# Software pipelining of the first phase: next pair's normalisation and recurrence preparation issued inside the current pair's tiles, rope loads split out

A Trainium2 kernel in raw Bass for eight cores, reviewed for correctness before it was run.

## The reference

~~~python
import math
import jax, jax.numpy as jnp
from jax import lax
import numpy as np
D_MODEL = 1024
BATCH = 8
SEQ = 8192
DEPTH = 1
N_META = 16
BLOCK = 128
PAD = BLOCK - N_META
HG_HEADS = 4
HG_K = 128
HG_V = 128
HG_KW = HG_HEADS * HG_K
HG_VW = HG_HEADS * HG_V
SUB = 16
ATT_HEADS = 8
ATT_KV_HEADS = 2
HEAD_DIM = 64
ATT_QW = ATT_HEADS * HEAD_DIM
ATT_KVW = ATT_KV_HEADS * HEAD_DIM
WINDOW = 128
ROPE_THETA = 10000.0
N_BRANCH = 2
D_FF = ((-(-8 * D_MODEL // 3) + 255) // 256) * 256
EPS = 1e-5
ALPHA = (2.0 * DEPTH) ** 0.25
BETA = (8.0 * DEPTH) ** -0.25
SPLIT_SIZES = (HG_KW, HG_KW, HG_VW, HG_VW, ATT_QW, ATT_KVW, ATT_KVW, N_BRANCH * D_MODEL)
IN_W = sum(SPLIT_SIZES)
kernel_name = "hgrn2_swa_sink_hybrid_deepnorm"
def layer_norm(x, g, b):
    xf = x.astype(jnp.float32)
    mu = jnp.mean(xf, axis=-1, keepdims=True)
    var = jnp.mean(jnp.square(xf - mu), axis=-1, keepdims=True)
    y = (xf - mu) * lax.rsqrt(var + EPS) * g.astype(jnp.float32) + b.astype(jnp.float32)
    return y.astype(x.dtype)
def rope(x, pos):
    half = HEAD_DIM // 2
    inv = ROPE_THETA ** (-jnp.arange(half, dtype=jnp.float32) / half)
    ang = pos.astype(jnp.float32)[:, None] * inv[None, :]
    cos = jnp.cos(ang)[None, :, None, :]
    sin = jnp.sin(ang)[None, :, None, :]
    xf = x.astype(jnp.float32)
    x1, x2 = xf[..., :half], xf[..., half:]
    return jnp.concatenate([x1 * cos - x2 * sin, x2 * cos + x1 * sin], axis=-1).astype(x.dtype)
def hgrn2_chunk(state, inp):
    q, k, v, log_f = inp
    B, H, C, K = q.shape
    V = v.shape[-1]
    n = C // SUB
    b = jnp.cumsum(log_f, axis=2)
    b_last = b[:, :, -1]
    o_inter = jnp.einsum('bhck,bhkv->bhcv', q * jnp.exp(b), state)
    qs = q.reshape(B, H, n, SUB, K)
    ks = k.reshape(B, H, n, SUB, K)
    vs = v.reshape(B, H, n, SUB, V)
    bs = b.reshape(B, H, n, SUB, K)
    tri = jnp.tril(jnp.ones((SUB, SUB), dtype=bool))[:, :, None]
    diff = bs[:, :, :, :, None, :] - bs[:, :, :, None, :, :]
    decay = jnp.exp(jnp.where(tri, diff, -jnp.inf))
    a_diag = jnp.einsum('bhntk,bhnsk,bhntsk->bhnts', qs, ks, decay)
    o_diag = jnp.einsum('bhnts,bhnsv->bhntv', a_diag, vs)
    b_ref = jnp.concatenate([jnp.zeros_like(bs[:, :, :1, 0]), bs[:, :, :-1, -1]], axis=2)
    q_off = qs * jnp.exp(bs - b_ref[:, :, :, None])
    earlier = (jnp.arange(C) // SUB)[None, :] < jnp.arange(n)[:, None]
    k_off = k[:, :, None] * jnp.exp(jnp.where(earlier[:, :, None],
                                              b_ref[:, :, :, None] - b[:, :, None], -jnp.inf))
    a_off = jnp.einsum('bhntk,bhnsk->bhnts', q_off, k_off)
    o_off = jnp.einsum('bhnts,bhsv->bhntv', a_off, v)
    o = o_inter + (o_diag + o_off).reshape(B, H, C, V)
    new_state = state * jnp.exp(b_last)[..., None] + jnp.einsum(
        'bhck,bhcv->bhkv', k * jnp.exp(b_last[:, :, None] - b), v)
    return new_state, o
def hgrn2_mixer(q_raw, f_raw, i_raw, g_raw, lower_bound, norm_g, valid):
    B, P, _ = q_raw.shape
    N = P // BLOCK
    f32 = jnp.float32
    q = jax.nn.silu(q_raw.astype(f32))
    fg = lower_bound + (1.0 - lower_bound) * jax.nn.sigmoid(f_raw.astype(f32))
    m = valid[None, :, None]
    log_f = jnp.where(m, jnp.log(fg), 0.0)
    k = jnp.where(m, 1.0 - fg, 0.0)
    v = i_raw.astype(f32)
    def to_chunks(t, dh):
        return t.reshape(B, N, BLOCK, HG_HEADS, dh).transpose(1, 0, 3, 2, 4)
    xs = (to_chunks(q, HG_K), to_chunks(k, HG_K), to_chunks(v, HG_V), to_chunks(log_f, HG_K))
    s0 = jnp.zeros((B, HG_HEADS, HG_K, HG_V), f32)
    _, o = lax.scan(hgrn2_chunk, s0, xs)
    o = o.transpose(1, 0, 3, 2, 4).reshape(B, P, HG_HEADS, HG_V)
    o = o * lax.rsqrt(jnp.mean(o * o, axis=-1, keepdims=True) + EPS) * norm_g.astype(f32)
    gate = jax.nn.silu(g_raw.astype(f32)).reshape(B, P, HG_HEADS, HG_V)
    return (o * gate).reshape(B, P, HG_VW).astype(q_raw.dtype)
def swa_sink_attention(q_raw, k_raw, v_raw, sinks, pos):
    B, P, _ = q_raw.shape
    NB = P // BLOCK
    G = ATT_HEADS // ATT_KV_HEADS
    f32 = jnp.float32
    q = rope(q_raw.reshape(B, P, ATT_HEADS, HEAD_DIM), pos).astype(f32)
    k = rope(k_raw.reshape(B, P, ATT_KV_HEADS, HEAD_DIM), pos).astype(f32)
    v = v_raw.reshape(B, P, ATT_KV_HEADS, HEAD_DIM).astype(f32)
    scale = HEAD_DIM ** -0.5
    qb = q.reshape(B, NB, BLOCK, ATT_KV_HEADS, G, HEAD_DIM)
    kb = k.reshape(B, NB, BLOCK, ATT_KV_HEADS, HEAD_DIM)
    vb = v.reshape(B, NB, BLOCK, ATT_KV_HEADS, HEAD_DIM)
    shift = lambda t: jnp.pad(t, ((0, 0), (1, 0), (0, 0), (0, 0), (0, 0)))[:, :-1]
    k_band = jnp.concatenate([shift(kb), kb], axis=2)
    v_band = jnp.concatenate([shift(vb), vb], axis=2)
    k_meta = k[:, PAD:BLOCK]
    v_meta = v[:, PAD:BLOCK]
    pos_b = pos.reshape(NB, BLOCK)
    pos_prev = jnp.concatenate([jnp.full((1, BLOCK), -1, pos.dtype), pos_b[:-1]], axis=0)
    key_pos = jnp.concatenate([pos_prev, pos_b], axis=1)[:, None, :]
    meta_pos = pos[PAD:BLOCK][None, None, :]
    qp = pos_b[:, :, None]
    band_ok = (key_pos >= N_META) & (key_pos <= qp) & (qp - key_pos < WINDOW)
    meta_ok = meta_pos <= qp
    neg = jnp.finfo(f32).min
    s_band = jnp.einsum('bnqhgd,bnkhd->bnhgqk', qb, k_band) * scale
    s_meta = jnp.einsum('bnqhgd,bmhd->bnhgqm', qb, k_meta) * scale
    s_band = jnp.where(band_ok[None, :, None, None], s_band, neg)
    s_meta = jnp.where(meta_ok[None, :, None, None], s_meta, neg)
    sink = jnp.broadcast_to(sinks.astype(f32).reshape(ATT_KV_HEADS, G)[None, None, :, :, None, None],
                            s_meta.shape[:-1] + (1,))
    p = jax.nn.softmax(jnp.concatenate([s_meta, s_band, sink], axis=-1), axis=-1)
    p_meta = p[..., :N_META]
    p_band = p[..., N_META:N_META + 2 * BLOCK]
    o = (jnp.einsum('bnhgqm,bmhd->bnqhgd', p_meta, v_meta)
         + jnp.einsum('bnhgqk,bnkhd->bnqhgd', p_band, v_band))
    return o.reshape(B, P, ATT_QW).astype(q_raw.dtype)
def setup_inputs(seed: int = 0) -> dict:
    key = jax.random.key(seed)
    ks = jax.random.split(key, 18)
    f32 = jnp.float32
    nrm = lambda k, shape, s: jax.random.normal(k, shape, f32) * s
    return {
        "x": nrm(ks[0], (BATCH, SEQ, D_MODEL), 1.0),
        "meta_tokens": nrm(ks[1], (N_META, D_MODEL), 1.0),
        "ln_emb_g": 1.0 + nrm(ks[2], (D_MODEL,), 0.02),
        "ln_emb_b": nrm(ks[3], (D_MODEL,), 0.02),
        "w_in": nrm(ks[4], (DEPTH, D_MODEL, IN_W), D_MODEL ** -0.5),
        "hg_lower_bounds": nrm(ks[5], (DEPTH + 1, HG_KW), 0.1),
        "hg_norm_g": 1.0 + nrm(ks[6], (DEPTH, HG_V), 0.02),
        "attn_sinks": nrm(ks[7], (DEPTH, ATT_HEADS), 0.5),
        "w_branch_hg": nrm(ks[8], (DEPTH, HG_VW, D_MODEL), HG_VW ** -0.5),
        "w_branch_attn": nrm(ks[9], (DEPTH, ATT_QW, D_MODEL), ATT_QW ** -0.5),
        "w_out": nrm(ks[10], (DEPTH, D_MODEL, D_MODEL), BETA * D_MODEL ** -0.5),
        "ln1_g": 1.0 + nrm(ks[11], (DEPTH, D_MODEL), 0.02),
        "ln1_b": nrm(ks[12], (DEPTH, D_MODEL), 0.02),
        "w_ffn_in": nrm(ks[13], (DEPTH, D_MODEL, 2 * D_FF), D_MODEL ** -0.5),
        "w_ffn_out": nrm(ks[14], (DEPTH, D_FF, D_MODEL), BETA * D_FF ** -0.5),
        "ln2_g": 1.0 + nrm(ks[15], (DEPTH, D_MODEL), 0.02),
        "ln2_b": nrm(ks[16], (DEPTH, D_MODEL), 0.02),
    }
def reference(x, meta_tokens, ln_emb_g, ln_emb_b, w_in, hg_lower_bounds, hg_norm_g, attn_sinks,
              w_branch_hg, w_branch_attn, w_out, ln1_g, ln1_b, w_ffn_in, w_ffn_out, ln2_g, ln2_b):
    B, S, D = x.shape
    P = S + BLOCK
    meta = jnp.broadcast_to(meta_tokens.astype(x.dtype)[None], (B, N_META, D))
    h = layer_norm(jnp.concatenate([meta, x], axis=1), ln_emb_g, ln_emb_b)
    h = jnp.pad(h, ((0, 0), (PAD, 0), (0, 0)))
    pos = jnp.arange(P, dtype=jnp.int32) - PAD
    valid = pos >= 0
    lbs = jnp.cumsum(jax.nn.softmax(hg_lower_bounds.astype(jnp.float32), axis=0), axis=0)
    split_idx = [sum(SPLIT_SIZES[:i + 1]) for i in range(len(SPLIT_SIZES) - 1)]
    for l in range(DEPTH):
        proj = h @ w_in[l]
        hq, hf, hi, hg, aq, ak, av, gates = jnp.split(proj, split_idx, axis=-1)
        y_hg = hgrn2_mixer(hq, hf, hi, hg, lbs[l], hg_norm_g[l], valid) @ w_branch_hg[l]
        y_att = swa_sink_attention(aq, ak, av, attn_sinks[l], pos) @ w_branch_attn[l]
        g_hg, g_att = jnp.split(jax.nn.sigmoid(gates), N_BRANCH, axis=-1)
        mix = (g_hg * y_hg + g_att * y_att) @ w_out[l]
        h = layer_norm(ALPHA * h + mix, ln1_g[l], ln1_b[l])
        a, u = jnp.split(h @ w_ffn_in[l], 2, axis=-1)
        h = layer_norm(ALPHA * h + (jax.nn.silu(a) * u) @ w_ffn_out[l], ln2_g[l], ln2_b[l])
    return h[:, BLOCK:]
~~~

## The kernel before

This version passed the check below.

Parts that the change does not touch are left out, as marked.

~~~python
import math
from contextlib import ExitStack
import numpy as np
import concourse.bass as bass
import concourse.mybir as mybir
from concourse.bass_utils import run_bass_kernel_spmd
F32 = mybir.dt.float32
BF16 = mybir.dt.bfloat16
AF = mybir.ActivationFunctionType
ALU = mybir.AluOpType
AX = mybir.AxisListType
D = 1024
SEQ = 8192
NTILES = SEQ // 128 + 1
N_META = 16
PAD = 112
IN_W = 4864
WA = 2816
D_FF = 2816
NJ = D_FF // 128
EPS = 1e-5
ALPHA = 2.0 ** 0.25
NCORES = 8
DMA_SCRATCH = 4096
BASE = 4224
TOP = 229344
# ... lines 27 to 42 left out
class Op:
    __slots__ = ("eng", "fn", "deps", "idx", "milestone", "semval", "dma", "dmacount", "reads", "writes",
                 "cost", "part", "left", "after", "ready", "banks", "kb", "tab", "port")
    def __init__(self, eng, fn, dma, reads, writes):
        self.eng = eng
# ... lines 48 to 55 left out
COST = {"pe": 1.73, "act": 0.6, "dve": 0.69, "pool": 0.8, "sp": 0.33}
HOP = 0.15
LAND = 2.0
RATE = {"sp": 250.0, "pool": 190.0}
RING = 2
SPARE = 2
TABLES = ("et", "el", "st")
SWITCH = 1.28
def arrange(ops, slots):
    bufs = {}
    for n, o in enumerate(ops):
        o.idx = n
        o.deps = {}
# ... lines 69 to 84 left out
        o.deps.pop(id(o), None)
        o.left = len(o.deps)
        o.after = []
        o.ready = 0.0
        o.banks = []
        for b in list(o.reads) + list(o.writes):
            if isinstance(b, Bank) and b not in o.banks:
                o.banks.append(b)
                b.left += 1
# ... lines 94 to 96 left out
    for o in ops:
        if o.banks:
            parts[o.part] = parts.get(o.part, 0) + 1
    free = [0.0] * 8
    held = [False] * 8
# ... lines 102 to 109 left out
    out = []
    while len(out) < len(ops):
        oldest = min(parts) if parts else 0
        pick = None
        for e in Sched.ENGS:
            for o in ready[e]:
                at = max(clock[e], o.ready)
                if o.port:
                    at = max(at, port)
                if o.dma is not None and e == "pool":
                    at = max(at, landed[e][-RING])
                need = sum(1 for b in o.banks if b.i is None)
                if need:
                    idle = sorted(free[i] for i in range(8) if not held[i])
                    if len(idle) < need + (0 if o.part == oldest else SPARE):
                        continue
                    at = max(at, idle[need - 1])
                if o.tab is not None and o.tab not in table:
                    at += SWITCH
                key = (at, 0, o.idx)
# ... lines 130 to 134 left out
        for b in o.banks:
            if b.i is None:
                b.i = min((i for i in range(8) if not held[i]), key=lambda i: free[i])
                held[b.i] = True
        if o.tab is not None and o.tab not in table:
            table = [k for k in TABLES if o.tab in k][-1 if o.tab == "e" and table == "st" else 0]
        end = at + o.cost
        clock[e] = end
# ... lines 143 to 159 left out
        if o.banks:
            parts[o.part] -= 1
            if not parts[o.part]:
                del parts[o.part]
    for b in bufs.values():
        b.w = None
# ... lines 166 to 171 left out
class Sched:
    ENGS = ("pe", "act", "dve", "pool", "sp")
    def __init__(self):
        self.ops = []
        self.part = 0
        self.placed = []
        self.dma_counts = {}
    def op(self, eng, fn, reads=(), writes=(), dma=None, cost=None, kb=256, tab=None, port=None):
        o = Op(eng, fn, dma, reads, writes)
        o.kb = kb
        o.tab = tab
        o.port = (eng == "pool" and dma is None) if port is None else port
        o.cost = COST[eng] if cost is None else cost
        o.part = self.part
        for b in list(o.reads) + list(o.writes):
            if b.hi and not b.met:
                b.met = True
                for old in self.placed:
                    if old.phase < b.phase and old.met and old.lo < b.hi and b.lo < old.hi:
                        if old not in o.writes:
                            o.writes.append(old)
        self.ops.append(o)
        return o
    def resolve(self):
        self.dma_counts = {}
        for o in self.ops:
# ... lines 198 to 202 left out
            for b in writes:
                if b.w is not None and id(b.w) not in o.deps:
                    o.deps[id(b.w)] = (b.w, "WAW")
                for r in b.r:
# ... lines 207 to 220 left out
    def finalize(self):
# ... lines 222 to 257 left out
        for o in self.ops:
            if o.dma is None and o.milestone:
                cnt[o.eng] += 1
                o.semval = cnt[o.eng]
    def emit(self, nc, block, sems, dma_sems):
        engobj = {"pe": "tensor", "act": "scalar", "dve": "vector", "pool": "gpsimd", "sp": "sync"}
        for eng in self.ENGS:
            myops = [o for o in self.ops if o.eng == eng]
# ... lines 266 to 302 left out
def build(NT=NTILES):
    nc = bass.Bass("TRN2", target_bir_lowering=False, dynamic_dma_scratch_size=DMA_SCRATCH)
    NOUT = (NT - 1) * 128
    def din(name, shape, dt=F32):
        return nc.dram_tensor(name, list(shape), dt, kind="ExternalInput").ap()
# ... lines 308 to 324 left out
    ln2_b = din("ln2_b", [1, D])
    rope_t = din("rope_t", [NTILES * 128, 128])
    cmat = din("cmat", [128, 640])
    out = nc.dram_tensor("y_out", [NOUT, D], F32, kind="ExternalOutput").ap()
    h_d = nc.dram_tensor("h_scr", [NTILES * 128, D], F32, kind="Internal").ap()
    hT_d = nc.dram_tensor("hT_scr", [NTILES, 128, 2048], BF16, kind="Internal").ap()
    oa_d = nc.dram_tensor("oa_scr", [NTILES * 128, D], BF16, kind="Internal").ap()
    h1_d = nc.dram_tensor("h1_scr", [NTILES * 128, D], F32, kind="Internal").ap()
    h1b_d = nc.dram_tensor("h1b_scr", [NTILES * 128, D], BF16, kind="Internal").ap()
    es = ExitStack()
    with es:
        sems = {e: es.enter_context(nc.semaphore("s_" + e)) for e in Sched.ENGS}
        ps = es.enter_context(nc.psum_tensor("ps", [128, 8, 512], F32))
        block = es.enter_context(nc.Block())
        SLOTS = [Buf("bank%d" % i) for i in range(8)]
        S = Sched()
# ... lines 341 to 344 left out
        K = 1024
        R_MID = (BASE, BASE + 64 * K)
        R_A = (BASE + 64 * K, TOP)
        R_B = (BASE + 64 * K, BASE + 147 * K)
        R_F = (BASE + 147 * K, TOP)
        RM = Region(nc, S, BASE, BASE + 64 * K, 0)
# ... lines 351 to 357 left out
        RA = Region(nc, S, R_A[0], R_A[1], 0)
        WBLK = [(512, 512), (1024, 512), (2560, 256), (0, 512), (1536, 512), (2048, 512)]
# ... lines 360 to 366 left out
        for i in range(2):
            t_, b_ = RA.one("hT_%d" % i, [128, 8, 256], BF16)
            hT.append(t_)
            BhT.append([b_, RA.buf("hT_%d_1" % i)])
        rt, Brt = RA.many("rt", [128, 128], F32, 3)
        Gemb, BG = RA.one("Gemb", [128, D], F32)
        Bemb, BB = RA.one("Bemb", [128, D], F32)
# ... lines 374 to 377 left out
        E, BE_ = RA.many("E", [128, 512], F32, 2)
# ... lines 379 to 386 left out
        T, BT = RA.one("T", [128, 4, 128], F32)
# ... lines 388 to 396 left out
        for i in range(2):
            t_, b_ = RA.one("qkr_%d" % i, [128, 640], BF16)
            qkr.append(t_)
            Bqkr.append([b_, RA.buf("qkr")])
        qkT, BqkT = RA.many("qkT", [128, 5, 128], BF16, 3)
        vaug, Bvaug = RA.many("vaug", [128, 2, 65], BF16, 4)
        kTm, BkTm = RA.one("kTm", [128, 32], BF16)
        vm, Bvm = RA.one("vm", [128, 2, 65], BF16)
        Ec, BEc = RA.many("Ec", [128, 2, 512], BF16, 2)
        Ep, BEp = RA.many("Ep", [128, 2, 512], BF16, 2)
        Em, BEm = RA.many("Em", [128, 512], BF16, 2)
        tk1, Btk1 = RA.one("tk1", [128, 128], F32)
        tk2, Btk2 = RA.one("tk2", [128, 128], F32)
        smask, Bsm = RA.one("smask", [128, 512], BF16)
        mask, Bmask = RA.one("mask", [128, 128], BF16)
        Bc = Bmask
        small = {}
        def sm(name, n, k=1):
            got = RA.many(name, [128, n], F32, k)
            return got if k > 1 else (got[0][0], got[1][0])
        nb, Bnb = sm("nb", 8, 2)
        bp, Bbp = sm("bp", 8, 2)
        c2, Bc2 = sm("c2", 4)
        nc2, _ = sm("nc2", 4)
        oc2, _ = sm("oc2", 4)
        lc2, _ = sm("lc2", 4)
        lb, Blb = sm("lb", 8)
        esink, Bes = sm("esink", 8)
        cneg, Bcn = sm("cneg", 4)
        ss, Bss = sm("ss", 4, 2)
        rsn, Brsn = sm("rsn", 4, 2)
        den, Bden = sm("den", 8, 2)
        rden, Brden = sm("rden", 8, 2)
        Dm, BDm = sm("Dm", 4, 2)
        st6, Bst6 = sm("st6", 12, 2)
        mv, Bmv = sm("mv", 2, 2)
        ve, Bve = sm("ve", 1, 2)
        rs, Brs = sm("rs", 1, 2)
        def bc(dst, src):
            return lambda e: e.dma_start(out=dst, in_=src.partition_broadcast(128))
        xs_ = x32[2]
        w_av = {}
        at = 0
        for c0, n in WBLK:
            w_av[c0] = w_a[:, at:at + 8 * n]
            at += 8 * n
        def load_win(c0):
            t = win[c0]
            S.op("pool", lambda e: e.dma_start(out=t[:].rearrange("p a b -> p (a b)"), in_=w_av[c0]),
                 reads=[BB], writes=[Bwin[c0]], dma="wa%d" % c0, cost=0.6, kb=4 * n)
        def load_tile(t):
            i = t % 3
            xb = x32[i]
            if t == 0:
                S.op("pool", lambda e: e.memset(xb[:], 0.0), writes=[Bx32[i]])
                S.op("sp", lambda e: e.dma_start(out=xb[PAD:128, :], in_=meta), reads=[Bx32[i]], writes=[Bx32[i]],
                     dma="x%d" % i, kb=64)
            else:
                S.op("sp", lambda e: e.dma_start(out=xb[:], in_=x[(t - 1) * 128:t * 128, :]), writes=[Bx32[i]],
                     dma="x%d" % i, kb=512)
            S.op("sp", lambda e: e.dma_start(out=rt[i][:], in_=rope_t[t * 128:(t + 1) * 128, :]), writes=[Brt[i]],
                 dma="rt%d" % i, kb=64)
        load_tile(0)
        S.op("sp", lambda e: e.dma_start(out=xs_[:, 0:640], in_=cmat), writes=[Bx32[2]], dma="c0", kb=384)
        S.op("sp", lambda e: e.dma_start(out=lb[:], in_=hg_lb), writes=[Blb], dma="c1", kb=8)
        S.op("sp", bc(Gemb[:], ln_emb_g), writes=[BG], dma="c3", kb=512)
        S.op("sp", bc(Bemb[:], ln_emb_b), writes=[BB], dma="c4", kb=512)
        S.op("sp", bc(esink[:], sinks), writes=[Bes], dma="c2", kb=8)
        for c0, n in WBLK[:3]:
            load_win(c0)
        S.op("dve", lambda e: e.tensor_copy(out=mask[:], in_=xs_[:, 0:128]), reads=[Bx32[2]], writes=[Bc])
        S.op("dve", lambda e: e.tensor_copy(out=smask[:], in_=xs_[:, 128:640]), reads=[Bx32[2]], writes=[Bsm])
        S.op("dve", lambda e: e.memset(cneg[:], -0.5), writes=[Bcn])
        S.op("dve", lambda e: e.tensor_tensor(out=c2[:], in0=lb[:, 0:4], in1=lb[:, 4:8], op=ALU.subtract),
             reads=[Blb], writes=[Bc2])
        S.op("act", lambda e: e.activation(out=c2[:], in_=c2[:], func=AF.Tanh, scale=0.5), reads=[Bc2], writes=[Bc2], tab="t")
        S.op("dve", lambda e: e.tensor_scalar(out=c2[:], in0=c2[:], scalar1=-0.25, scalar2=0.25, op0=ALU.mult,
                                              op1=ALU.add), reads=[Bc2], writes=[Bc2])
        S.op("dve", lambda e: e.tensor_scalar(out=nc2[:], in0=c2[:], scalar1=-1.0, scalar2=None, op0=ALU.mult),
             reads=[Bc2], writes=[Bc2])
        S.op("dve", lambda e: e.tensor_scalar(out=oc2[:], in0=c2[:], scalar1=-1.0, scalar2=1.0, op0=ALU.mult,
                                              op1=ALU.add), reads=[Bc2], writes=[Bc2])
        S.op("act", lambda e: e.activation(out=lc2[:], in_=c2[:], func=AF.Ln), reads=[Bc2], writes=[Bc2], cost=0.2, tab="l")
        S.op("act", lambda e: e.activation(out=esink[:], in_=esink[:], func=AF.Exp), reads=[Bes], writes=[Bes], tab="e")
        S.op("pool", lambda e: e.memset(T[:], 0.0), writes=[BT])
        for i in range(2):
            S.op("dve", (lambda e, i=i: e.memset(Em[i][:], 0.0)), writes=[BEm[i]])
        for i in range(4):
            S.op("dve", (lambda e, i=i: e.memset(vaug[i][:], 1.0)), writes=[Bvaug[i]])
        S.op("dve", lambda e: e.memset(dec[2][:], 1.0), writes=[Bdec[2]])
        S.op("dve", lambda e: e.memset(kTm[:], 0.0), writes=[BkTm])
        S.op("dve", lambda e: e.memset(zt[:], 0.0), writes=[Bzt])
        S.op("dve", lambda e: e.memset(vm[:], 0.0), writes=[Bvm])
        def turn(dst, src, reads, writes, name, kb):
            S.op("sp", lambda e: e.dma_start_transpose(out=dst, in_=src), reads=reads, writes=writes, dma=name, kb=kb)
        def layer_norm(k, b, Bb, G, BGt, Bt, BBt, eps, cn, Bcnt, sets):
            st, Bst, m, Bm, v_, Bv_, r, Br = sets
            def f(e):
                e.bn_stats(out=st[:, 0:6], in_=b[:, 0:512])
                return e.bn_stats(out=st[:, 6:12], in_=b[:, 512:1024])
            S.op("dve", f, reads=[Bb], writes=[Bst], cost=1.4)
            S.op("dve", lambda e: e.bn_aggr(out=m[:], in_=st[:]), reads=[Bst], writes=[Bm], cost=0.2)
            S.op("pool", lambda e: e.tensor_scalar(out=v_[:], in0=m[:, 1:2], scalar1=eps, scalar2=None, op0=ALU.add),
                 reads=[Bm], writes=[Bv_], cost=0.25)
            S.op("pool", lambda e: e.tensor_tensor(out=r[:], in0=v_[:], in1=cn, op=ALU.pow), reads=[Bv_, Bcnt],
                 writes=[Br], cost=0.58)
            S.op("dve", lambda e: e.scalar_tensor_tensor(out=b[:], in0=b[:], scalar=m[:, 0:1], in1=G[:],
                                                         op0=ALU.subtract, op1=ALU.mult),
                 reads=[Bb, Bm, BGt], writes=[Bb], cost=1.28, port=True)
            S.op("dve", lambda e: e.scalar_tensor_tensor(out=b[:], in0=b[:], scalar=r[:, 0:1], in1=Bt[:],
                                                         op0=ALU.mult, op1=ALU.add),
                 reads=[Bb, Br, BBt], writes=[Bb], cost=1.28, port=True)
        Bhd = [Buf("hd%d" % t) for t in range(NT)]
        BhTd = [Buf("hTd%d" % t) for t in range(NT)]
        BoTd = [Buf("oTd%d" % t) for t in range(NT)]
        Bh1d = [Buf("h1d%d" % t) for t in range(NT)]
        Bh1Td = [Buf("h1Td%d" % t) for t in range(NT)]
        def norm_tile(t, hb, slot):
            i, i2 = t % 3, t % 2
            xb = x32[i]
            layer_norm(i2, xb, Bx32[i], Gemb, BG, Bemb, BB, EPS, cneg[:, 0:1], Bcn,
                       (st6[i2], Bst6[i2], mv[i2], Bmv[i2], ve[i2], Bve[i2], rs[i2], Brs[i2]))
            if t > 0:
                S.op("sp", lambda e: e.dma_start(out=h_d[t * 128:(t + 1) * 128, :], in_=xb[:]), reads=[Bx32[i]],
                     writes=[Bhd[t]], dma="hs%d" % i, kb=512)
            S.op("act", lambda e: e.copy(out=hbf[i2][:], in_=xb[:]), reads=[Bx32[i]], writes=[Bhbf[i2]], cost=1.06)
            turn(hT[hb][:, :, slot * 128:(slot + 1) * 128], hbf[i2][:], [Bhbf[i2]], [BhT[hb][slot]],
                 "hT%d" % i2, 400)
        def head_proj(hb, nt, c0, hp, bk):
            n = nt * 128
            def f(e):
                inst = None
# ... lines 529 to 533 left out
                return inst
            S.op("pe", f, reads=BhT[hb][0:nt] + [Bwin[c0]], writes=[bk], cost=0.95 * nt)
        def tok_proj(hb, slot, c0, n, bk):
            def f(e):
# ... lines 538 to 542 left out
            S.op("pe", f, reads=[BhT[hb][slot], Bwin[c0]], writes=[bk], cost=1.73 * n / 512)
        def rec_prep(p, tiles):
            nt = len(tiles)
            hb = p % 2
            n2 = 2 * nt * 128
            g4 = 4 * nt
            d3 = p % 3
            for hp in range(2):
                bk = Bank()
                head_proj(hb, nt, 512, hp, bk)
                S.op("act", (lambda e, bk=bk, hp=hp: e.activation(
                    out=thf[hb][:, hp * n2:(hp + 1) * n2], in_=psb(bk)[:, 0:n2], func=AF.Tanh, scale=-0.5)),
                     reads=[bk], writes=[Bthf[hb]], tab="t")
            if p == 0:
                v4 = thf[hb][:, 0:2 * n2].rearrange("p (h t) -> p h t", h=4)
                S.op("dve", lambda e: e.memset(v4[:, :, 0:PAD], -1.0), reads=[Bthf[hb]], writes=[Bthf[hb]])
            n = nt * 128
            g2 = 2 * nt
            def three(a):
                return a.rearrange("p (g s) -> p g s", s=128)
            bE = [Bank(), Bank()]
            for hp in range(2):
# ... lines 565 to 582 left out
                S.op("dve", (lambda e, gs=gs, mid=mid, hp=hp: e.tensor_tensor(
                    out=bp[hb][:, gs].rearrange("p (h t) -> p h t", t=nt),
                    in0=mid.rearrange("p (h t) a -> p h (t a)", t=nt),
                    in1=lc2[:, 2 * hp:2 * hp + 2].unsqueeze(2).to_broadcast([128, 2, nt]), op=ALU.add)),
                     reads=[Blnf[hp], Bc2], writes=[Bbp[hb]], cost=0.1)
                def e_fn(e, hp=hp):
# ... lines 589 to 616 left out
            for hp in range(2):
                gs = slice(hp * g2, (hp + 1) * g2)
                bk = Bank()
                head_proj(hb, nt, 0, hp, bk)
                S.op("act", (lambda e, bk=bk: e.activation(out=psb(bk)[:, 0:n2], in_=psb(bk)[:, 0:n2],
                                                           func=AF.Silu)), reads=[bk], writes=[bk], tab="s")
                S.op("dve", (lambda e, bk=bk, hp=hp, gs=gs: e.tensor_tensor(
                    out=qs[hb][:, gs, :], in0=three(psb(bk)[:, 0:n2]), in1=three(E[hp][:, 0:n2]), op=ALU.mult)),
                     reads=[bk, BE_[hp]], writes=[Bqs[hb]])
        def value_proj(p, t, slot):
            bk = Bank()
            tok_proj(p % 2, slot, 1024, 512, bk)
            S.op("act", lambda e: e.copy(out=v_bf[t % 4][:], in_=psb(bk)), reads=[bk], writes=[Bv[t % 4]])
        def gate_proj(p, t, slot):
            bk = Bank()
            i2 = t % 2
# ... lines 633 to 635 left out
        def rope(t, bk, nh, dst, Bdst, u1, Bu1, u2, Bu2):
            r = rt[t % 3]
            def src():
                return psb(bk)[:, 0:nh * 64].rearrange("p (h d) -> p h d", d=64)
# ... lines 640 to 642 left out
            S.op("dve", lambda e: e.tensor_tensor(out=u1v, in0=src(),
                                                  in1=r[:, 0:64].unsqueeze(1).to_broadcast([128, nh, 64]),
                                                  op=ALU.mult),
                 reads=[bk, Brt[t % 3]], writes=[Bu1], cost=0.16 + 0.067 * nh)
            S.op("dve", lambda e: e.tensor_tensor(
                out=u2[:, 0:nh * 64].rearrange("p (h a d) -> p h a d", a=2, d=32),
                in0=psb(bk)[:, 0:nh * 64].rearrange("p (h a d) -> p h a d", a=2, d=32)[:, :, ::-1, :],
                in1=r[:, 64:128].rearrange("p (a d) -> p a d", a=2).unsqueeze(1).to_broadcast([128, nh, 2, 32]),
                op=ALU.mult),
                 reads=[bk, Brt[t % 3]], writes=[Bu2], cost=0.16 + 0.067 * nh)
            S.op("pool", lambda e: e.tensor_tensor(out=dst, in0=ordered(u1), in1=ordered(u2), op=ALU.add),
                 reads=[Bu1, Bu2], writes=[Bdst], cost=0.2 + 0.12 * nh)
        def keys(p, t, slot):
            i4 = t % 4
            bk = Bank()
# ... lines 658 to 663 left out
            if t == 0:
# ... lines 665 to 667 left out
                for g in range(2):
                    S.op("sp", (lambda e, g=g: e.dma_start(out=vm[32 * g:32 * g + 16, g, :],
                                                           in_=vaug[0][PAD:128, g, :])),
                         reads=[Bvaug[0], Bvm], writes=[Bvm], dma="vm%d" % g, kb=8)
        def queries(p, t, slot):
            bk = Bank()
            tok_proj(p % 2, slot, 2048, 512, bk)
# ... lines 675 to 677 left out
            turn(qkT[i3][:], qkr[i2][:], Bqkr[i2], [BqkT[i3]], "qkT%d" % i3, 300)
        def recur(p, t, slot, nt):
            hb, i2, i4 = p % 2, t % 2, t % 4
            vb = v_bf[i4]
            def gi(hh):
                return hh * nt + slot
            dn = dec[p % 3][:, 0:4 * nt, :].rearrange("p (h t) c -> p h t c", t=nt)[:, :, slot, :]
            if slot == 0:
                np_ = 1 if p <= 1 else 2
                pv = dec[(p - 1) % 3][:, 0:4 * np_, :].rearrange("p (h t) c -> p h t c", t=np_)[:, :, np_ - 1, :]
            else:
                pv = dec[p % 3][:, 0:4 * nt, :].rearrange("p (h t) c -> p h t c", t=nt)[:, :, slot - 1, :]
            S.op("pool", lambda e: e.tensor_tensor(out=Dm[i2][:].unsqueeze(2), in0=dn[:, :, 0:1], in1=pv[:, :, 1:2],
                                                   op=ALU.mult),
# ... lines 692 to 751 left out
            S.op("pool", lambda e: e.tensor_tensor(out=oa[i2][:, 0:512].rearrange("p (h v) -> p h v", h=4),
# ... lines 753 to 755 left out
                 cost=1.05)
        def attend(t):
            i2, i4, p4 = t % 2, t % 4, (t - 1) % 4
            i3, p3 = t % 3, (t - 1) % 3
# ... lines 760 to 779 left out
            def m_fn(e):
                e.matmul(psb(bm)[0:32, :], kTm[0:64, :], qT2[0:64, :], start=True, stop=True)
                return e.matmul(psb(bm)[32:64, :], kTm[64:128, :], qT2[64:128, :], start=True, stop=True)
            S.op("pe", m_fn, reads=[BkTm, BqkT[i3]], writes=[bm], cost=0.33)
            S.op("act", lambda e: e.activation(out=Em[i2][0:64, :], in_=psb(bm)[0:64, :], func=AF.Exp, scale=0.125),
                 reads=[bm], writes=[BEm[i2]], tab="e")
            bo = [Bank(), Bank()]
            def pv_fn(e):
                inst = None
                for h8 in range(8):
                    g, j = h8 // 4, h8 % 4
                    o_ap = psb(bo[g])[:, j * 65:(j + 1) * 65]
                    js = slice(j * 128, (j + 1) * 128)
                    e.matmul(o_ap, Ec[i2][:, g, js], vaug[i4][:, g, :], start=True, stop=False)
                    if has_prev:
                        e.matmul(o_ap, Ep[i2][:, g, js], vaug[p4][:, g, :], start=False, stop=False)
                    inst = e.matmul(o_ap, Em[i2][:, js], vm[:, g, :], start=False, stop=True)
                return inst
            S.op("pe", pv_fn, reads=[BEc[i2], BEm[i2], Bvaug[i4], Bvm] + ([BEp[i2], Bvaug[p4]] if has_prev else []),
                 writes=bo, cost=0.8)
            for g in range(2):
                def ov(g=g):
                    return psb(bo[g])[:, 0:260].rearrange("p (j d) -> p j d", d=65)
                S.op("dve", (lambda e, ov=ov, g=g: e.tensor_tensor(
                    out=den[i2][:, 4 * g:4 * g + 4].unsqueeze(2), in0=ov()[:, :, 64:65],
                    in1=esink[:, 4 * g:4 * g + 4].unsqueeze(2), op=ALU.add)),
                     reads=[bo[g], Bes], writes=[Bden[i2]], cost=0.16)
            S.op("dve", lambda e: e.reciprocal(out=rden[i2][:], in_=den[i2][:]), reads=[Bden[i2]],
                 writes=[Brden[i2]], cost=0.2)
            for g in range(2):
                def ov(g=g):
                    return psb(bo[g])[:, 0:260].rearrange("p (j d) -> p j d", d=65)
                S.op("dve", (lambda e, ov=ov, g=g: e.tensor_tensor(
                    out=oa[i2][:, 512 + 256 * g:768 + 256 * g].rearrange("p (j d) -> p j d", d=64), in0=ov()[:, :, 0:64],
                    in1=rden[i2][:, 4 * g:4 * g + 4].unsqueeze(2).to_broadcast([128, 4, 64]), op=ALU.mult)),
                     reads=[bo[g], Brden[i2]], writes=[Boa[i2][1 + g]], cost=0.43)
        def branch_out(t):
            i2 = t % 2
            S.op("sp", lambda e: e.dma_start(out=oa_d[t * 128:(t + 1) * 128, :], in_=oa[i2][:]), reads=Boa[i2],
                 writes=[BoTd[t]], dma="oas%d" % i2)
        def mid_weights(k):
            gate = [Bhd[2 * k + 1]]
            if k < 8:
                S.op("pool", lambda e: e.dma_start(out=wg[k][:].rearrange("p a b c -> p (a b c)"), in_=w_g[k]),
                     reads=gate, writes=[Bwg[k]], dma="wg%d" % k, cost=0.6, kb=1024)
            else:
                t_, b_, src = ((wbh, Bwbh, w_bhg), (wba, Bwba, w_batt), (wo, Bwo, w_out))[k - 8]
                S.op("pool", lambda e: e.dma_start(out=flat(t_), in_=src), reads=gate, writes=[b_],
                     dma="wm%d" % k, cost=0.6, kb=4096 if t_ is wo else 2048)
        pairs = [[0]] + [[t, t + 1] for t in range(1, NT, 2)]
        loaded = [0]
        def prefetch(p):
            if p < len(pairs):
                for t in pairs[p]:
                    if t > loaded[0]:
                        load_tile(t)
                        loaded[0] = t
        prefetch(1)
        for c0, n in WBLK[3:]:
            load_win(c0)
        for p, tiles in enumerate(pairs):
            nt = len(tiles)
            S.part = 4 * p
            prefetch(p)
            for s, t in enumerate(tiles):
                norm_tile(t, p % 2, s)
            if p > 0:
                S.op("sp", (lambda e, p=p: e.dma_start(out=hT_d[p], in_=flat(hT[p % 2]))), reads=BhT[p % 2],
                     writes=[BhTd[p]], dma="hTs%d" % (p % 2), kb=512)
            S.part = 4 * p + 1
            rec_prep(p, tiles)
            for s, t in enumerate(tiles):
                S.part = 4 * p + 2 + s
                value_proj(p, t, s)
                keys(p, t, s)
                if t > 0:
                    queries(p, t, s)
                    gate_proj(p, t, s)
                recur(p, t, s, nt)
                if t > 0:
                    attend(t)
                    branch_out(t)
            if 4 <= p < 15:
                mid_weights(p - 4)
        RB = Region(nc, S, R_B[0], R_B[1], 1)
        hTg, BhTg = [], []
        oTg, BoTg = [], []
        for i in range(2):
            t_, b_ = RB.one("hTg_%d" % i, [128, 2, 8, 256], BF16)
            hTg.append(t_)
            BhTg.append([b_, RB.buf("hTg")])
            t_, b_ = RB.one("oTg_%d" % i, [128, 8, 512], BF16)
            oTg.append(t_)
            BoTg.append([b_])
        G1, BG1 = RB.one("G1", [128, D], F32)
        B1, BB1 = RB.one("B1", [128, D], F32)
        ng, Bng = RB.one("ng", [128, 1], F32)
        cnb, Bcnb = RB.one("cnb", [128, 1], F32)
        th, Bth = RB.many("th", [128, 512], BF16, 4)
        m1, Bm1 = RB.many("m1", [128, 512], BF16, 2)
        rr, Brr = RB.many("rr", [128, 512], F32, 2)
        mT, BmT = RB.many("mT", [128, 8, 512], BF16, 2)
        hin, Bhin = RB.many("hin", [128, D], F32, 3)
        h1b, Bh1b = RB.many("h1b", [128, D], BF16, 2)
        sets1 = []
        for i in range(2):
            a = RB.one("st6b_%d" % i, [128, 12], F32)
            b = RB.one("mvb_%d" % i, [128, 2], F32)
            c = RB.one("veb_%d" % i, [128, 1], F32)
            d = RB.one("rsb_%d" % i, [128, 1], F32)
            sets1.append(a + b + c + d)
        P0 = 4 * len(pairs) + 4
        S.part = P0
        tiles2 = list(range(1, NT))
        groups = [tiles2[i:i + 4] for i in range(0, len(tiles2), 4)]
        def load_mid(g):
            gi = g % 2
            for k in range(2):
                S.op("sp", (lambda e, k=k: e.dma_start(out=hTg[gi][:, k, :, :].rearrange("p c q -> p (c q)"),
                                                       in_=hT_d[2 * g + 1 + k])),
                     reads=[BhTd[2 * g + 1 + k]], writes=[BhTg[gi][k]], dma="hTg%d_%d" % (gi, k), kb=512)
            t0 = groups[g][0] * 128
            S.op("sp", lambda e: e.dma_start_transpose(out=oTg[gi][:], in_=oa_d[t0:t0 + 512, :]),
                 reads=[BoTd[t] for t in groups[g]], writes=BoTg[gi], dma="oTg%d" % gi, kb=1800)
        def load_hin(t):
            i = t % 3
            S.op("sp", lambda e: e.dma_start(out=hin[i][:], in_=h_d[t * 128:(t + 1) * 128, :]), reads=[Bhd[t]],
                 writes=[Bhin[i]], dma="hin%d" % i, kb=512)
        S.op("sp", bc(G1[:], ln1_g), writes=[BG1], dma="c5", kb=512)
        S.op("sp", bc(B1[:], ln1_b), writes=[BB1], dma="c6", kb=512)
        S.op("sp", lambda e: e.dma_start(out=ng[:], in_=hg_ng), writes=[Bng], dma="c7", kb=8)
        load_mid(0)
        S.op("dve", lambda e: e.memset(cnb[:], -0.5), writes=[Bcnb])
        S.op("dve", lambda e: e.tensor_scalar(out=flat(wbh), in0=flat(wbh), scalar1=ng[:, 0:1], scalar2=None,
                                              op0=ALU.mult), reads=[Bwbh, Bng], writes=[Bwbh],
             cost=2.3)
        RF = Region(nc, S, R_F[0], R_F[1], 1)
        wfi, Bwfi, wfo, Bwfo = [], [], [], []
        NEARLY = 18
        for j in range(NEARLY):
            t_, b_ = RF.one("wfi%d" % j, [128, 2, 8, 128], BF16)
            wfi.append(t_)
# ... lines 922 to 963 left out
        def out_tile(g, k, t):
# ... lines 965 to 980 left out
            layer_norm(0, r, Bhin[i], G1, BG1, B1, BB1, EPS / (ALPHA * ALPHA), cnb[:, 0:1], Bcnb, sets1[i2])
            S.op("sp", lambda e: e.dma_start(out=h1_d[t * 128:(t + 1) * 128, :], in_=r[:]), reads=[Bhin[i]],
                 writes=[Bh1d[t]], dma="h1o%d" % i, kb=512)
            S.op("act", lambda e: e.copy(out=h1b[i2][:], in_=r[:]), reads=[Bhin[i]], writes=[Bh1b[i2]], cost=1.06)
            S.op("sp", lambda e: e.dma_start(out=h1b_d[t * 128:(t + 1) * 128, :], in_=h1b[i2][:]), reads=[Bh1b[i2]],
                 writes=[Bh1Td[t]], dma="h1bo%d" % i2)
        for g in range(len(groups)):
            S.part = P0 + 2 * g
            if g + 1 < len(groups):
                load_mid(g + 1)
            merge_group(g)
            S.part = P0 + 2 * g + 1
            for k, t in enumerate(groups[g]):
                load_hin(t)
                out_tile(g, k, t)
                at = 4 * g + k - 6
                if at >= 0 and at % 3 == 0 and at // 3 < NEARLY:
                    load_wfi(at // 3, [Bh1d[t - 1]])
        P1 = P0 + 2 * len(groups)
        S.part = P1
        RW = Region(nc, S, R_MID[0], R_MID[1], 2)
        for j in range(NEARLY, NJ):
# ... lines 1003 to 1009 left out
        RC = Region(nc, S, R_B[0], R_B[1], 2)
# ... lines 1011 to 1025 left out
        def load_group(g):
            gi = g % 2
            t0 = groups[g][0] * 128
            S.op("sp", lambda e: e.dma_start_transpose(out=hTf[gi][:], in_=h1b_d[t0:t0 + 512, :]),
                 reads=[Bh1Td[t] for t in groups[g]], writes=[BhTf[gi]], dma="hTf%d" % gi, kb=1800)
        def load_h1(t):
            i = t % 3
            S.op("sp", lambda e: e.dma_start(out=h1in[i][:], in_=h1_d[t * 128:(t + 1) * 128, :]), reads=[Bh1d[t]],
                 writes=[Bh1in[i]], dma="h1in%d" % i, kb=512)
        def ffn_in(g, j):
# ... lines 1036 to 1052 left out
        def ffn_out(t, k):
# ... lines 1054 to 1068 left out
            layer_norm(0, r, Bh1in[i], G2, BG2, B2, BB2, EPS / (ALPHA * ALPHA), cn2[:, 0:1], Bcn2, sets2[i2])
            S.op("sp", lambda e: e.dma_start(out=out[(t - 1) * 128:t * 128, :], in_=r[:]), reads=[Bh1in[i]],
                 dma="out%d" % i, kb=512)
        load_group(0)
        for j in range(NEARLY, NJ):
            load_wfi(j, [])
        for j in range(NJ):
            S.op("pool", (lambda e, j=j: e.dma_start(out=wfo[j][:], in_=w_fo[j])), writes=[Bwfo[j]],
                 dma="wo%d" % j, cost=0.6, kb=512)
        S.op("sp", bc(G2[:], ln2_g), writes=[BG2], dma="c8", kb=512)
        S.op("sp", bc(B2[:], ln2_b), writes=[BB2], dma="c9", kb=512)
        S.op("dve", lambda e: e.memset(cn2[:], -0.5), writes=[Bcn2])
        for g in range(len(groups)):
            S.part = P1 + 2 * g
            if g + 1 < len(groups):
                load_group(g + 1)
            for j in range(NJ):
                ffn_in(g, j)
            S.part = P1 + 2 * g + 1
            for k, t in enumerate(groups[g]):
                load_h1(t)
                ffn_out(t, k)
        S.ops = arrange(S.ops, SLOTS)
        S.finalize()
        dsems = {k: es.enter_context(nc.semaphore("d_" + k)) for k in S.dma_counts}
# ... lines 1094 to 1099 left out
def _const_tables():
# ... lines 1101 to 1105 left out
    sin = np.sin(ang).astype(np.float32)
    rope_t = np.concatenate([cos, cos, -sin, sin], axis=1).astype(np.float32)
    s = np.arange(128)
    upper = (s[:, None] <= s[None, :]).astype(np.float32)
    steps = np.broadcast_to((np.arange(512) % 128 != 0).astype(np.float32)[None, :], (128, 512))
    cmat = np.ascontiguousarray(np.concatenate([upper, steps], axis=1).astype(np.float32))
    return rope_t, cmat
def _in_maps(inputs, cores):
    rope_t, cmat = _const_tables()
    f = lambda a: np.ascontiguousarray(np.asarray(a, dtype=np.float32))
    def rows(w):
# ... lines 1117 to 1124 left out
    shared = {
# ... lines 1126 to 1141 left out
        "ln2_b": f(inputs["ln2_b"]).reshape(1, D),
        "rope_t": rope_t,
        "cmat": cmat,
    }
# ... lines 1146 to 1153 left out
~~~

## The change

The change overlaps consecutive tile pairs in the first phase. The layer norm and the recurrence preparation of pair p+1 are issued among the tiles of pair p, so the list scheduler has independent work to fill engine gaps and PSUM banks. Loads of `x` move to right after the norm that frees their buffers. Rope tables get their own `load_rope`, issued two tiles ahead through the three `rt` slots.

~~~diff
--- before.py
+++ after.py
@@ -453,11 +453,16 @@
                      dma="x%d" % i, kb=64)
             else:
                 S.op("sp", lambda e: e.dma_start(out=xb[:], in_=x[(t - 1) * 128:t * 128, :]), writes=[Bx32[i]],
                      dma="x%d" % i, kb=512)
-            S.op("sp", lambda e: e.dma_start(out=rt[i][:], in_=rope_t[t * 128:(t + 1) * 128, :]), writes=[Brt[i]],
-                 dma="rt%d" % i, kb=64)
+        def load_rope(t):
+            i = t % 3
+            if t < NT:
+                S.op("sp", lambda e: e.dma_start(out=rt[i][:], in_=rope_t[t * 128:(t + 1) * 128, :]),
+                     writes=[Brt[i]], dma="rt%d" % i, kb=64)
         load_tile(0)
+        load_rope(0)
+        load_rope(1)
         S.op("sp", lambda e: e.dma_start(out=xs_[:, 0:640], in_=cmat), writes=[Bx32[2]], dma="c0", kb=384)
         S.op("sp", lambda e: e.dma_start(out=lb[:], in_=hg_lb), writes=[Blb], dma="c1", kb=8)
         S.op("sp", bc(Gemb[:], ln_emb_g), writes=[BG], dma="c3", kb=512)
         S.op("sp", bc(Bemb[:], ln_emb_b), writes=[BB], dma="c4", kb=512)
@@ -836,30 +841,37 @@
                         loaded[0] = t
         prefetch(1)
         for c0, n in WBLK[3:]:
             load_win(c0)
-        for p, tiles in enumerate(pairs):
-            nt = len(tiles)
-            S.part = 4 * p
-            prefetch(p)
-            for s, t in enumerate(tiles):
-                norm_tile(t, p % 2, s)
-            if p > 0:
+        def norm_pair(p):
+            if p < len(pairs):
+                for s, t in enumerate(pairs[p]):
+                    norm_tile(t, p % 2, s)
                 S.op("sp", (lambda e, p=p: e.dma_start(out=hT_d[p], in_=flat(hT[p % 2]))), reads=BhT[p % 2],
                      writes=[BhTd[p]], dma="hTs%d" % (p % 2), kb=512)
-            S.part = 4 * p + 1
-            rec_prep(p, tiles)
+                prefetch(p + 1)
+        def tile(p, t, s, nt):
+            value_proj(p, t, s)
+            keys(p, t, s)
+            if t > 0:
+                queries(p, t, s)
+                gate_proj(p, t, s)
+            recur(p, t, s, nt)
+            if t > 0:
+                attend(t)
+                branch_out(t)
+            load_rope(t + 2)
+        norm_pair(0)
+        rec_prep(0, pairs[0])
+        for p, tiles in enumerate(pairs):
             for s, t in enumerate(tiles):
-                S.part = 4 * p + 2 + s
-                value_proj(p, t, s)
-                keys(p, t, s)
-                if t > 0:
-                    queries(p, t, s)
-                    gate_proj(p, t, s)
-                recur(p, t, s, nt)
-                if t > 0:
-                    attend(t)
-                    branch_out(t)
+                S.part = 4 * p + s
+                if s == min(1, len(tiles) - 1):
+                    norm_pair(p + 1)
+                tile(p, t, s, len(tiles))
+                if s == min(0, len(tiles) - 1) and p + 1 < len(pairs):
+                    S.part = 4 * p + s + 1
+                    rec_prep(p + 1, pairs[p + 1])
             if 4 <= p < 15:
                 mid_weights(p - 4)
         RB = Region(nc, S, R_B[0], R_B[1], 1)
         hTg, BhTg = [], []
~~~

## The check

The check is the build for the chip, then a run in the instruction-level simulator with its race detector on. The run must end, and the outputs must be finite and agree with the reference within bounds. The ways it can end:

A. it passes
B. a data race: two accesses to the same memory (SBUF, PSUM or DRAM) that nothing orders, a PSUM bank conflict among them
C. a semaphore race: a wait that different increments can meet, or an increment or clear that is not ordered with a wait and can change what the wait sees
D. deadlock or hang: instructions wait on each other for ever, whether the build finds the cycle, the simulator stops, or the run times out
E. NaN or inf turns up in an output or on the way
F. wrong values: finite, but they differ from the reference by more than the check allows
G. a read of memory that was never written or still holds another tile's data, or an access out of bounds
H. the build refuses the kernel: no space, an operand or instruction that the hardware rules do not allow, or a check of the builder such as low-precision accumulation
I. the chip stops the program with an error

## The review, before the run

All dependencies come from program order over `Buf` objects (RAW, WAR, WAW), and `arrange` reorders only within them. The emission order of `S.op` calls therefore defines the meaning of the kernel. Any misplaced call becomes a properly synchronised wrong read, not a race.

**Emission order of `norm_pair` and `rec_prep` (least trust).** The prologue emits `norm_pair(0)` then `rec_prep(0, ...)`, which is correct. For p=0 the tile list is `[0]`. `s == min(1, 0)` fires at s=0, so `norm_pair(1)`, `tile(0,0,0,1)` and `rec_prep(1)` come out in a good order.

For p=1 the list is `[1, 2]`:
- At s=0, `s == min(1, len(tiles) - 1)` compares 0 with 1, so no norm is emitted. `tile(1,1,0,2)` is emitted. Then `s == min(0, len(tiles) - 1)` is true, and `rec_prep(2, [3,4])` is emitted.
- At s=1, `norm_pair(2)` is emitted, after the preparation that consumes it.

`rec_prep(2)` calls `head_proj(hb=0, nt=2, ...)` with `reads=BhT[hb][0:nt]`. At that point `hT[0]` holds only tile 0, in slot 0. Slot 1, columns 128:256 of each of the 8 blocks, has never been written, because pair 0 has one tile and no shown memset touches `hT`. The later `norm_pair(2)` gets a WAR edge behind this read, so the scheduler cannot repair the order.

The forget-gate and query projections for tile 4 thus multiply unwritten SBUF, which the simulator fills with NaN. Tile 3 uses tile 0's activations. The NaN passes through `AF.Tanh` into gate, key and decay, then into the recurrent state, which carries it to every later tile. Each later pair would also read `hT` from two pairs back, so even without NaN the values would be wrong.

**Store of pair 0.** The old guard `if p > 0` around `hT_d[p]` is gone. `norm_pair(0)` now emits `dma_start(out=hT_d[0], in_=flat(hT[0]))`, which also copies unwritten slot 1. `load_mid` reads only `hT_d[2*g+1+k]`, index 1 and up, so this NaN is never consumed. A strict check on DMA data could still stop here first.

**Safe on inspection.**
- `rt`: `load_rope(t + 2)` reuses slot (t-1)%3 after tile t is emitted. Tiles 0 and 1 are preloaded, and `t < NT` bounds the tail.
- `x32`: `prefetch(p + 1)` follows the norms of pair p. Tiles 3 and 4 overwrite slots 0 and 1 behind the norm, the bf16 copy and, for slot 1, the `h_d` store. The constants in `x32[2]` are read by earlier ops.
- `dec` has three slots: `rec_prep(p+1)` writes (p+1)%3 while `recur(p)` reads p%3 and (p-1)%3. The `dec[2]` preset is read by tile 0 before `rec_prep(2)`.
- `thf`, `bp` and `qs` alternate by parity. Pair p-1 is fully emitted before `rec_prep(p+1)`.
- Token projections of pair p follow `norm_pair(p)`, so values, keys, attention queries and the later `hT_d` reads are right.
- DMA semaphore names keep the same slot parity, and increments are counted from the op list.
- PSUM: part 4p+1 now mixes `rec_prep(p+1)` with tile s=1, so once it is the oldest part both draw on 8 banks without `SPARE`. The visible holds are one or two banks each and drain soon. A stuck `arrange` is possible but unlikely.

**Which symptom.** The edges are consistent, so no race is expected. Unwritten SBUF is filled with NaN, so the fault should show as NaN in an intermediate or in the output. A report naming an uninitialised read is the main alternative. Finite wrong values would need that slot to hold finite data.

Chances: A 2%, B 2%, C 1%, D 4%, E 62%, F 11%, G 16%, H 1%, I 1%.

Forecast: E

## The result

The version read memory that it had not written, or went out of bounds.

~~~text
RuntimeError: Attempt to read data for sbuf tensor hT_0_66 (id: 28) accessed memory that's partially uninitialized
~~~

## The repair

A later version passed the same check. Against the failing version:

~~~diff
--- before.py
+++ after.py
@@ -840,38 +840,39 @@
                         load_tile(t)
                         loaded[0] = t
         prefetch(1)
         for c0, n in WBLK[3:]:
             load_win(c0)
         def norm_pair(p):
             if p < len(pairs):
                 for s, t in enumerate(pairs[p]):
                     norm_tile(t, p % 2, s)
-                S.op("sp", (lambda e, p=p: e.dma_start(out=hT_d[p], in_=flat(hT[p % 2]))), reads=BhT[p % 2],
-                     writes=[BhTd[p]], dma="hTs%d" % (p % 2), kb=512)
+                if p > 0:
+                    S.op("sp", (lambda e, p=p: e.dma_start(out=hT_d[p], in_=flat(hT[p % 2]))), reads=BhT[p % 2],
+                         writes=[BhTd[p]], dma="hTs%d" % (p % 2), kb=512)
                 prefetch(p + 1)
         def tile(p, t, s, nt):
             value_proj(p, t, s)
             keys(p, t, s)
             if t > 0:
                 queries(p, t, s)
                 gate_proj(p, t, s)
             recur(p, t, s, nt)
             if t > 0:
                 attend(t)
                 branch_out(t)
             load_rope(t + 2)
         norm_pair(0)
         rec_prep(0, pairs[0])
         for p, tiles in enumerate(pairs):
             for s, t in enumerate(tiles):
                 S.part = 4 * p + s
-                if s == min(1, len(tiles) - 1):
+                if s == min(0, len(tiles) - 1):
                     norm_pair(p + 1)
                 tile(p, t, s, len(tiles))
                 if s == min(0, len(tiles) - 1) and p + 1 < len(pairs):
                     S.part = 4 * p + s + 1
                     rec_prep(p + 1, pairs[p + 1])
             if 4 <= p < 15:
                 mid_weights(p - 4)
         RB = Region(nc, S, R_B[0], R_B[1], 1)
         hTg, BhTg = [], []
~~~

## Which parts matter

Each of these was run through the same check:

- only the part of the repair at lines 849 to 850 (from `S.op("sp", (lambda e, p=p: e.dma_start(out=hT_d[p], in_=flat(hT[p % 2]`) of the failing version: read memory that it had not written, or went out of bounds, as before
- only the part of the repair at lines 868 to 868 (from `if s == min(1, len(tiles) - 1):`) of the failing version: read memory that it had not written, or went out of bounds, as before

## Why

Two places read the second half of `hT[0]` before anything writes it. The message names that tensor, `hT_0_66`, and says it is "partially uninitialized". `hT[0]` is `[128, 8, 256]`. `norm_tile` fills only `hT[hb][:, :, slot * 128:(slot + 1) * 128]`, so each tile writes one half of every block. Pair 0 is `[0]`, a single tile, so `norm_pair(0)` writes slot 0 only. No line printed above initialises the rest.

**First reader: the store.** The old loop guarded the copy to `hT_d[p]` with `if p > 0:`. The new `norm_pair` drops that guard, so `norm_pair(0)` emits `dma_start(out=hT_d[p], in_=flat(hT[p % 2]))` over all 256 columns. Columns 128:256 have never been written. Nothing needs this store, since `load_mid` reads `hT_d[2 * g + 1 + k]`, index 1 and up.

**Second reader: the early preparation.** The order of `S.op` calls fixes the dependences.
- For p=0, `min(1, len(tiles) - 1)` is 0. `norm_pair(1)`, tile 0 and `rec_prep(1, ...)` are emitted in that order, which is right.
- For p=1 the tiles are `[1, 2]` and the same expression is 1. At s=0 no norm is emitted. Tile 1 is emitted, and then `if s == min(0, len(tiles) - 1)` holds, so `rec_prep(2, ...)` is emitted.
- `norm_pair(2)` is emitted only at s=1, after its consumer.

`rec_prep(2)` has `hb = 0` and `nt = 2`, and its `head_proj` lists `reads=BhT[hb][0:nt]`. Slot 0 then holds tile 0 instead of tile 3, and slot 1 is still unwritten. The later norm gets a write-after-read edge behind this read, so `arrange` must keep the wrong order. For every later p the preparation would use activations from two pairs back.

**The repair.** Both changes are needed, and the part runs decide this. With only the store's guard restored, the check still fails in the same way, which leaves the early preparation as the reader. With only `min(1, ...)` changed to `min(0, ...)`, it also still fails in the same way, which leaves the store.

The change to `min(0, ...)` emits `norm_pair(p + 1)` at s=0, before the tile and before `rec_prep(p + 1, ...)`. It is a cure, because the projections now depend on the right norm. Restoring `if p > 0:` removes a store whose result nobody reads. It loses nothing, and it takes away the incomplete read. The repair has no other lines.

**Not settled.** The message does not say which of the two reads the simulator met first in the failing version. Both depend on pair 0's norm, and `arrange` may reorder them. The part runs report the same kind of failure, but their own messages are not printed. What values the ordering fault would have given with the check out of the way was not run.

## On a chip

The early preparation would do harm: by the code, the recurrence's forget-gate and query projections of pair p+1 (p ≥ 1), and the keys and decays made from that gate, would use activations from two pairs back, and for tile 4 whatever bytes lay in the unwritten half, giving wrong outputs with no error that the code would raise. The pair 0 store would only copy stray bytes into `hT_d[0]`, which `load_mid` never loads, so there only the checker objects. This rests on the code; no chip run is shown.

## The review in hindsight

The review found both reads. It counted the p=1 trip out and saw `rec_prep(2)` emitted before `norm_pair(2)`. It named the unwritten slot 1 of `hT[0]`, and it noted that the guard on the store was gone. The cause is the one the result confirms.

The letter was wrong: it forecast E and gave G 16%. The step was "Unwritten SBUF is filled with NaN, so the fault should show as NaN in an intermediate or in the output." It assumed that the read would go through and that its value would be the first symptom. But the read itself comes before any NaN it could produce, and the review had already established two reads of memory that was never written.

It also played down the store: "this NaN is never consumed." That is true of the data, but the part run with only the ordering repaired shows that the store alone fails the check. The sentence that followed, "A strict check on DMA data could still stop here first", was the right lead and deserved more weight.

## What to carry to other kernels

When a loop is software-pipelined over a tracker that takes dependences from program order, write out the emission order for the first two or three trips and check that each producer is emitted before its consumer. A short first trip breaks symmetry: here a one-tile pair made the order right for p=0 and wrong from p=1 on. When code moves into a helper, compare its guards with the old ones, because even a store whose result nobody reads can fail the check if its source was only partly written. Two faults can share one message, so repairing one need not make the check pass.
